# A change to a kernel

A Trainium2 kernel in raw Bass. Each change is traced through the code before it is run; then its result is given, and at the end why.

## The inputs

From the reference program:

~~~python
D_MODEL = 2048
BATCH = 1
SEQ = 256
DEPTH = 2
N_A = DEPTH // 2
N_B = DEPTH - N_A
SSM_WIDTH = D_MODEL
SSM_GROUP = 16
SSM_GROUPS = SSM_WIDTH // SSM_GROUP
SSM_STATE = 64
N_HEADS = 16
N_KV = 4
HPG = N_HEADS // N_KV
HEAD_DIM = D_MODEL // N_HEADS
ATT_WIDTH = N_HEADS * HEAD_DIM
N_BRANCH = 3
CMP_LEN = 32
CMP_STRIDE = 16
SEL_LEN = 64
SEL_TOPK = 16
WINDOW = 512
WIN_QBLOCK = 128
SEL_QCHUNK = 32
SEL_BONUS = 1e3
NEG = -1e30
EPS = 1e-6
DEPTH_2 = 1
GDN_HEADS = 8
GDN_HEAD_DIM = 128
GDN_WIDTH = GDN_HEADS * GDN_HEAD_DIM
GDN_CONV = 4
GDN_CHUNK = 64
MOBA_HEADS = 8
MOBA_HEAD_DIM = 128
MOBA_WIDTH = MOBA_HEADS * MOBA_HEAD_DIM
MOBA_BLOCK = 256
MOBA_TOPK = 3
MOBA_Q_CHUNK = 16
REL_BUCKETS = 32
REL_MAX_DIST = 2048
D_FF = ((8 * D_MODEL // 3 + 255) // 256) * 256
PROJ_SPLITS = (GDN_WIDTH,) * 4 + (GDN_HEADS,) * 2 + (MOBA_WIDTH,) * 3 + (D_MODEL,) * 2
D_PROJ = sum(PROJ_SPLITS)
RMS_EPS = 1e-6
NEG_INF = -1e30
_drawn_inputs = setup_inputs
def setup_inputs(seed=0):
    out = dict(first_inputs(seed))
    for name, value in second_inputs(seed + 1).items():
        if name != "x":
            out[name + "_2"] = value
    return out
def setup_inputs(seed=0):
    import zlib
    import numpy as np
    out = dict(_drawn_inputs(seed))
    spreads = {}
    factors = {'norm_g': 8.0,
     'mod_b': 8.0,
     'ssm_lam_re': 8.0,
     'ssm_b_glu': 8.0,
     'kv_norm_g': 8.0,
     'kv_mod_b': 8.0,
     'cmp_pe': 8.0,
     'cmp_b1': 8.0,
     'cmp_b2': 26.499,
     'q_norm_w_2': 6.084,
     'k_norm_w_2': 5.703}
    for name, (base, spread) in spreads.items():
        noise = np.random.default_rng([zlib.crc32(name.encode()), seed]).standard_normal(out[name].shape)
        drawn = base * np.exp(spread * noise) if base else spread * noise
        out[name] = __import__('jax').numpy.asarray(drawn.astype(out[name].dtype))
    for name, factor in factors.items():
        out[name] = (out[name] * factor).astype(out[name].dtype)
    return out
~~~

## The kernel

This version passes the check below. Parts that the changes do not touch are left out, as marked.

~~~python
import math
from contextlib import ExitStack
import numpy as np
import concourse.bass as bass
import concourse.mybir as mybir
F32 = mybir.dt.float32
ALU = mybir.AluOpType
ACT = mybir.ActivationFunctionType
AX_X = mybir.AxisListType.X
ds = bass.ds
P = 128
T = 256
TT = T // P
D = 2048
KD = D // P
QUARTER = KD // 4
RING = 4
SLOT_COLS = 256
SLOT = KD * SLOT_COLS
# ... lines 20 to 22 left out
HEADS, KV, HPG, DH = 16, 4, 4, 128
# ... lines 24 to 41 left out
for _name, _n in COLS:
    COL[_name] = (sum(n for _, n in COLS[:len(COL)]), _n)
NCOLS = sum(n for _, n in COLS)
# ... lines 45 to 47 left out
for _name, _n in CONSTS:
    CON[_name] = (sum(n for _, n in CONSTS[:len(CON)]), _n)
NCON = sum(n for _, n in CONSTS)
# ... lines 51 to 53 left out
for _name, _n in ORDER:
    BASE[_name] = sum(n for _, n in ORDER[:len(BASE)])
COUNT = dict(ORDER)
MIXED = ("u", "z", "glu", "out", "kv", "q")
DENSE = {n: 0 if n == "mod0" else c // 2 if n in MIXED else c for n, c in ORDER}
PBASE = {n: sum(DENSE[m] for m, _ in ORDER[:k]) for k, (n, _) in enumerate(ORDER)}
PAIRS = {"mod0": 0} | {n: 8 + 4 * k for k, n in enumerate(MIXED)}
ROWS = ("mod0", "z")
LATE = [("zc", 8), ("zs", 16), ("o", 8), ("gdn", 12), ("za", 4), ("qb", 4), ("kb", 4), ("vb", 4),
        ("ga", 8), ("gb", 4), ("gb2", 4), ("bra", 8), ("brb", 8), ("out2", 8)]
LRING = 3
LBASE = {n: sum(c for _, c in LATE[:k]) for k, (n, _) in enumerate(LATE)}
LCOUNT = dict(LATE)
LSLOTS = sum(c for _, c in LATE)
EARLY = sum(n for _, n in ORDER)
SPLIT = {"zc": range(8), "o": range(1, 8), "ga": range(1, 8), "gb": range(4), "gb2": range(4),
         "bra": range(1, 8), "brb": (1, 2, 3, 5, 6), "out2": range(1, 8)}
SPLITS = [(n, k) for n, _ in LATE if n in SPLIT for k in SPLIT[n]]
SPLIT_INDEX = {x: m for m, x in enumerate(SPLITS)}
ACTED = ("zc", "ga", "gb", "gb2")
ACT_BASE = {n: sum(len(SPLIT[m]) for m in ACTED[:k]) for k, n in enumerate(ACTED)}
MODS_FIRST = ("out", "kv", "q")
TURNS = {n: 4 * k for k, n in enumerate(m for m in MIXED if m not in ROWS)}
def build(nc, t):
    ctx = ExitStack()
    with ctx:
# ... lines 80 to 84 left out
        xT = sb("xT", [P, KD, T])
        hT = sb("hT", [P, KD, T])
# ... lines 87 to 94 left out
        w_gate = sb("w_gate", [P, KD, 48])
        w_beta = sb("w_beta", [P, KD, 16])
# ... lines 97 to 100 left out
        c_act = sb("c_act", [P, KD])
        mod = sb("mod", [P, 128])
        gain = sb("gain", [P, KD])
# ... lines 104 to 107 left out
        def B(k, lo=0, n=4096):
            return arena[:, 4096 * k + lo:4096 * k + lo + n]
        def tiles(ap):
            return ap.rearrange("p (j n) -> p j n", n=T)
# ... lines 112 to 157 left out
        def stream_mixed(sp, name, src, mod_src):
            with sp.Fori(0, COUNT[name] // 8) as i:
                def rows(p):
                    for x, (n, r) in enumerate(mod_slots(name, i, p)):
                        load(sp, n, r, mod_src(i, 2 * PAIRS[name] + 2 * p + x))
                for p in range(2):
                    if name in MODS_FIRST:
                        rows(p)
                    for k in (2 * p, 2 * p + 1):
                        n, r = place(name, i, k)
# ... lines 168 to 170 left out
        def tiles_of(name, count=SLOT):
            view = t["t_" + name]
            def src(i, k):
                from_ = view[k:k + 1] if isinstance(i, int) and i == 0 else view[ds(4 * i + k, 1)]
                return (lambda slot: slot[:, 0:count]), from_.rearrange("o p n -> (o p) n")
            return src
        def steps(eng, name, body, count=None):
            count = DENSE[name] if count is None else count
            if count // 4 > 1:
                with eng.Fori(0, count // 4) as i:
                    for k in range(4):
                        body(i, k)
            else:
                for k in range(count - count % 4):
                    body(0, k)
            for k in range(count - count % 4, count):
                body(0, k)
        def place(name, i, k):
# ... lines 189 to 193 left out
        def slot_ready(pe, name, i, k):
            n, r = place(name, i, k)
# ... lines 196 to 198 left out
        def dense(pe, name, act, kd=KD, ready=None):
            def body(i, k):
                s = slot_ready(pe, name, i, k)
                w = ring[:, s, :].rearrange("p (j n) -> p j n", n=SLOT_COLS)
# ... lines 203 to 218 left out
        def dense_slot(pe, name, i, k, act, ready=None):
            s = slot_ready(pe, name, i, k)
            w = ring[:, s, :].rearrange("p (j n) -> p j n", n=SLOT_COLS)
            for f in range(2):
                for j in range(KD):
                    if ready and f == 0 and j % QUARTER == 0:
                        pe.wait_ge(ready[0], ready[1] + j // QUARTER + 1)
                    last = nc.tensor.matmul(bank[s][:, T * f:T * f + T], w[:, j, P * f:P * f + P], act[:, j, :],
                                            start=j == 0, stop=j == KD - 1)
            last.then_inc(products, 1)
        def dense_piece(s, act, first, count):
            w = ring[:, s, :].rearrange("p (j n) -> p j n", n=SLOT_COLS)
            for m in range(first, first + count):
                f, j = m // KD, m % KD
                last = nc.tensor.matmul(bank[s][:, T * f:T * f + T], w[:, j, P * f:P * f + P], act[:, j, :],
                                        start=j == 0, stop=j == KD - 1)
            if first + count == 2 * KD:
                last.then_inc(products, 1)
        def dense_rows(pe, name, act):
            def body(i, k):
                s = slot_ready(pe, name, i, k)
                w = ring[:, s, :].rearrange("p (j n) -> p j n", n=SLOT_COLS)
                for f in range(TT):
                    for j in range(KD):
                        last = nc.tensor.matmul(bank[s][:, T * f:T * f + T], act[:, j, P * f:P * f + P], w[:, j, :],
                                                start=j == 0, stop=j == KD - 1)
# ... lines 245 to 248 left out
        MOD_BANK = {n: 2 + k % 2 for k, n in enumerate(TURNS)}
        def mod_pair(dve, name, i, k):
# ... lines 251 to 255 left out
            for j in range(KD):
                at = slice(SLOT_COLS * j, SLOT_COLS * j + SLOT_COLS)
# ... lines 258 to 262 left out
                if j < KD - 1:
# ... lines 264 to 287 left out
        def mod_rows(n, out):
            w = ring[:, n % RING, :].rearrange("p (j n) -> p j n", n=SLOT_COLS)
            for a in range(KD // 4):
                for q in range(4):
                    j = 4 * a + q
                    last = nc.tensor.matmul(out[32 * q:32 * q + 32, :], c_act[:, j:j + 1].to_broadcast([P, 32]), w[:, j, :],
                                            start=a == 0, stop=a == KD // 4 - 1)
# ... lines 295 to 299 left out
        def product_ready(act, name, i, k):
            act.wait_ge(products, 4 * i + PBASE[name] + k + 1)
            act.wait_ge(params_in, 16 * N_PARAMS)
            n, r = place(name, i, k)
# ... lines 304 to 325 left out
        def pe_mean_square(pe, sq):
            pe.wait_ge(sq_ready, 1)
            for j in range(KD):
                last = nc.tensor.matmul(A(0, 0, T), ones[:], sq[:, T * j:T * j + T], start=j == 0, stop=j == KD - 1)
            last.then_inc(ms_ready, 1)
        sq_sum = [W[:, 1024:1536], W[:, 1536:2048]]
        def pool_squares(pool, name):
# ... lines 333 to 339 left out
            def body(i, k):
                pool.wait_ge(sq_ready, 4 * i + first + k + 1)
                for n, room in enumerate(rooms):
                    x = sq_sum[n].rearrange("p (f n) -> p f n", f=2)
                    nc.gpsimd.tensor_tensor(x, x, tiles(room)[:, ds(8 * i + 2 * k, 2), :], ALU.add)
                pool.drain().then_inc(sum_ready, 1)
            steps(pool, name, body, 8)
        SUMS = {"out": 1, "o": 2, "out2": 3}
        sum_ready = sem("sum_ready")
        def pe_residual(pe, name, act):
            dense(pe, name, act)
            pe.wait_ge(sum_ready, 8 * SUMS[name])
            for n in range(1 if SQUARES[name][2] is None else 2):
                for f in range(2):
                    last = nc.tensor.matmul(A(n, 0, T), ones[:], sq_sum[n][:, T * f:T * f + T], start=f == 0, stop=f == 1)
            last.then_inc(ms_ready, 1)
        def act_residual(act, name, dst, k):
            first, sq, sq_gain = SQUARES[name]
            o = COL["final_g"][0]
            def body(i, k):
                s = product_ready(act, name, i, k)
                at = ds(8 * i + 2 * k, 2)
                to, from_ = dst[:, at, :], bank[s][:].rearrange("p (f n) -> p f n", f=2)
                if name == "out":
                    to = to.rearrange("p f (c s) -> p f s c", s=2)
                    from_ = bank[s][:].rearrange("p (f s c) -> p f s c", f=2, s=2)
                nc.scalar.activation(to, from_, ACT.Copy).then_inc(slot_free[s], 1)
                loop_wait(act, x_ready, 4 * i + first + k + 1)
                last = nc.scalar.activation(tiles(sq)[:, at, :], xT[:, at, :], ACT.Square)
                if sq_gain is not None:
                    for f in range(2):
                        at = 2 * k + f
                        last = nc.scalar.activation(tiles(sq_gain)[:, ds(8 * i + at, 1), :].rearrange("p o n -> p (o n)"),
                                                    xT[:, ds(8 * i + at, 1), :].rearrange("p o n -> p (o n)"), ACT.Square,
                                                    scale=cols[:, ds(8 * i + o + at, 1)])
# ... lines 375 to 384 stand in the diff
            for n in range(1 if SQUARES[name][2] is None else 2):
                for f in range(2):
                    last = nc.tensor.matmul(A(n, 0, T), ones[:], sq_sum[n][:, T * f:T * f + T], start=f == 0, stop=f == 1)
            last.then_inc(ms_ready, 1)
        def act_late_residual(act, name, dst, k):
            first, sq, sq_gain = SQUARES[name]
            o = COL["final_g"][0]
            def squares_of(s):
                loop_wait(act, x_ready, first + s + 1)
                last = nc.scalar.activation(two_tiles(tiles(sq), s), two_tiles(xT, s), ACT.Square)
                if sq_gain is not None:
                    for j in (2 * s, 2 * s + 1):
                        last = nc.scalar.activation(tiles(sq_gain)[:, j, :], xT[:, j, :], ACT.Square,
                                                    scale=cols[:, o + j:o + j + 1])
                last.then_inc(sq_ready, 1)
            for s in range(LCOUNT[name]):
                if s in SPLIT[name]:
                    late_keep(act, name, s)
                else:
                    late_drain(act, name, s, two_tiles(dst, s))
                if s:
                    squares_of(s - 1)
            squares_of(LCOUNT[name] - 1)
            act_root(act, k)
        def dve_late_residual(dve, name, x, t_all, out, gate):
            for s in range(LCOUNT[name]):
                if s == 0:
                    dve_half_sums(dve, quarters(x), t_all)
                    dve.drain().then_inc(halves_ready, 1)
                else:
                    dve_last_sum(dve, name, s)
                if s + 1 < LCOUNT[name]:
# ... lines 417 to 419 left out
                wait_out(dve, LBASE[name] + s)
# ... lines 421 to 448 left out
        def dve_residual(dve, name, out, gate):
            def body(i, k):
                if name in TURNS and k % 2 == 0:
                    mod_pair(dve, name, i, k // 2)
                n, r = place(name, i, k)
# ... lines 454 to 470 left out
        late_raw = [ring[:, (EARLY + q) % RING, :] for q in range(LRING)]
        late_spare = ring[:, (EARLY + LRING) % RING, :]
        late_in = [sem(f"late_in{q}") for q in range(LRING)]
        late_done = sem("late_done")
# ... lines 475 to 486 left out
        def wait_stage_out(eng, name):
            n = LBASE[name] + LCOUNT[name] - 1
            wait_out(eng, n - 1)
            wait_out(eng, n)
        def late_bank(n):
            return bank[2 * (n % 2)], bank[2 * (n % 2) + 1]
        def late_half(name):
            return 4 if name in ("bra", "brb") else 8
        def late_load(sp, name, k, count=SLOT):
            n = LBASE[name] + k
            if n < LRING:
                wait_early(sp, (EARLY + n) % RING)
            else:
                sp.wait_ge(late_done, n - LRING + 1)
            sp.dma_start(late_raw[n % LRING][:, 0:count], t["t_" + name][k]).then_inc(late_in[n % LRING], 16)
        def late_stream(sp, name, first=0, last=None):
            for k in range(first, LCOUNT[name] if last is None else last):
                late_load(sp, name, k, 512 * late_half(name))
        def late_ready(pe, n):
            pe.wait_ge(late_in[n % LRING], 16 * (n // LRING + 1))
            if n < 2:
                for s in (2 * n, 2 * n + 1):
                    wait_early(pe, s)
            else:
                wait_out(pe, n - 2)
        def late_plain(pe, name, k, act, first=0, count=None, ready=None, rows=False):
            n, kd = LBASE[name] + k, 2 * late_half(name)
            out = late_bank(n)[0]
            if first == 0:
                late_ready(pe, n)
            w = late_raw[n % LRING][:, 0:SLOT_COLS * kd].rearrange("p (j n) -> p j n", n=SLOT_COLS)
            end = 2 * kd if count is None else first + count
            for x in range(first, end):
                f, j = x // kd, x % kd
                if ready and f == 0 and j % QUARTER == 0:
                    pe.wait_ge(ready[0], ready[1] + j // QUARTER + 1)
                if rows:
                    last = nc.tensor.matmul(out[:, T * f:T * f + T], act[:, j, P * f:P * f + P], w[:, j, :],
                                            start=j == 0, stop=j == kd - 1)
                else:
                    last = nc.tensor.matmul(out[:, T * f:T * f + T], w[:, j, P * f:P * f + P], act[:, j, :],
                                            start=j == 0, stop=j == kd - 1)
            if end == 2 * kd:
                last.then_inc(late_done, 1)
        def late_weights(name, k):
            n, half = LBASE[name] + k, late_half(name)
            return late_raw[n % LRING][:, 0:512 * half].rearrange("p (j a f n) -> p a f j n", a=2, f=2, n=P)
# ... lines 534 to 546 left out
        def late_split(pe, name, k, x, t_all, halves, first=0, count=None):
            n, m, half = LBASE[name] + k, SPLIT_INDEX[name, k], late_half(name)
            w, (s1, s2) = late_weights(name, k), late_two_sums(name, k)
            t1, t2, t3, t4 = t_all
            one, two = late_bank(n)
            if first == 0:
                late_ready(pe, n)
            end = 7 * half if count is None else first + count
            for step in range(first, end):
# ... lines 556 to 573 left out
                if step == 7 * half - 1:
                    last.then_inc(late_done, 1)
        def late_keep(act, name, k):
            n, m = LBASE[name] + k, SPLIT_INDEX[name, k]
            loop_wait(act, late_first, m + 1)
            nc.scalar.copy(join_keep[n % 2], late_bank(n)[0][:, 0:P]).then_inc(late_kept, 1)
        def late_drain(act, name, k, to, func=ACT.Copy, scale=1.0, rows=False):
            n = LBASE[name] + k
            loop_wait(act, late_done, n + 1)
            nc.scalar.activation(to, late_bank(n)[0][:].rearrange("p (f n) -> p f n", f=2), func,
                                 scale=scale).then_inc(late_out[n % 2], 1)
        def late_act(act, name, k, x, func):
            act.wait_ge(params_in, 16 * N_PARAMS)
            wait_out(act, LBASE[name] + k)
# ... lines 588 to 590 left out
        def dve_sums(dve, name, k, parts=(0, 1)):
            v, m = nc.vector, SPLIT_INDEX[name, k]
            n = LBASE[name] + k
            w, (s1, s2) = late_weights(name, k), late_two_sums(name, k)
            if 0 in parts:
                if m == 0:
                    wait_early(dve, (EARLY + LRING) % RING)
                dve.wait_ge(late_in[n % LRING], 16 * (n // LRING + 1))
                if m > 1:
                    old, at = SPLITS[m - 2]
                    dve.wait_ge(late_done, LBASE[old] + at + 1)
# ... lines 602 to 612 left out
        def dve_join(dve, name, k, to):
            v, n, m = nc.vector, LBASE[name] + k, SPLIT_INDEX[name, k]
            one, two = late_bank(n)
# ... lines 616 to 620 left out
            dve.wait_ge(late_done, n + 1)
# ... lines 622 to 630 left out
        def dve_half_sums(dve, x, t_all, parts=(0, 1, 2, 3)):
            v = nc.vector
            t1, t2, t3, t4 = t_all
            def over(out, a, b):
                ends = {0}
                for x_ in (out, b):
                    lengths = [piece.shape[1] for piece in pieces(x_)]
                    ends |= {sum(lengths[:q + 1]) for q in range(len(lengths))}
# ... lines 639 to 656 left out
        h_quarters = quarters(hT[:])
        zc_halves = four(B(5), 8)
        o_halves = four(hT[:].rearrange("p j n -> p (j n)"), 8)
# ... lines 660 to 664 left out
        bra_halves = four(hT[:].rearrange("p j n -> p (j n)")[:, 0:2048], 4)
        brb_halves = four(hT[:].rearrange("p j n -> p (j n)")[:, 2048:4096], 4)
# ... lines 667 to 684 left out
        def act_start(act):
# ... lines 686 to 688 left out
            nc.scalar.activation(c_act[:], col("c"), ACT.Silu).then_inc(c_ready, 1)
# ... lines 690 to 695 left out
        ROW_STAGE = [W[:, SLOT_COLS * k:SLOT_COLS * k + SLOT_COLS] for k in range(2)]
        FIRST_TURNED = 8
        def pe_mod0(pe):
# ... lines 699 to 701 left out
            for n in range(COUNT["mod0"]):
# ... lines 703 to 705 left out
                mod_rows(n, bank[n % 2][:, 0:SLOT_COLS])
# ... lines 707 to 715 left out
        def act_mod0(act):
            for n in range(COUNT["mod0"]):
# ... lines 718 to 720 left out
                nc.scalar.copy(ROW_STAGE[n % 2], bank[n % 2][:, 0:SLOT_COLS]).then_inc(slot_free[n % RING], 1)
# ... lines 722 to 728 left out
        def dve_norm0(dve):
            nc.vector.scalar_tensor_tensor(gain[:], SC0, 1.0, col("norm_g", 0, 16), ALU.add, ALU.mult)
            x4 = xT[:].rearrange("p j (c s) -> p j s c", s=2)
            h4 = hT[:].rearrange("p j (s c) -> p j s c", s=2)
            r4 = rstd[:].rearrange("p (o c s) -> p o s c", o=1, s=2).to_broadcast([P, QUARTER, 2, P])
            for q in range(4):
# ... lines 735 to 737 left out
                for j in range(QUARTER * q, QUARTER * q + QUARTER):
                    last = nc.vector.tensor_scalar(hT[:, j, :], hT[:, j, :], gain[:, j:j + 1], SH0[:, j:j + 1],
# ... lines 740 to 742 left out
        u_all, z_all = tiles(B(0)), tiles(B(1))
        hflat = hT[:].rearrange("p j n -> p (j n)")
# ... lines 745 to 750 left out
        MS, ZC = xflat[:, 2048:3072], xflat[:, 3072:4096]
# ... lines 752 to 906 left out
        def z_place(b):
            m = b // 2
            i, k = m // 4, m % 4
            n, r = place("z", i, k)
# ... lines 911 to 913 left out
        def act_ssm(act):
# ... lines 915 to 917 left out
            for b in range(SBLOCKS):
# ... lines 919 to 922 left out
                if b % 2:
# ... lines 924 to 929 left out
                    nc.scalar.copy(rstd[:], bank[3][:, 0:SLOT_COLS]).then_inc(slot_free[row % RING], 1)
            finish(SBLOCKS - 1)
            act.drain()
            nc.scalar.activation(B(1), B(1), ACT.Silu).then_inc(z_kept, 1)
        def pe_ssm(pe):
# ... lines 935 to 944 left out
            def outputs(b):
# ... lines 946 to 950 left out
                zc, zs = planes(ZC), planes(ZS)
# ... lines 952 to 954 left out
                for m, (c, z, r) in enumerate(((CA_RE, zc, 0), (CA_RE, zs, 1), (CA_IM, zs, 0), (CA_IM, zc, 1))):
# ... lines 956 to 958 left out
                for m, (c, z, r) in enumerate(((C_RE, zc, 0), (C_RE, zs, 1), (C_IM, zs, 0), (C_IM, zc, 1))):
# ... lines 960 to 965 left out
            for b in range(SBLOCKS):
# ... lines 967 to 973 left out
                dense_piece(n % RING, hT, KD * (b % 2), KD)
                if b % 2 == 0:
                    if m:
                        old, old_turn = row_place(m - 1)
                        wait_free(pe, old + RING, old_turn)
# ... lines 979 to 981 left out
                    mod_rows(row, bank[3][:, 0:SLOT_COLS])
# ... lines 983 to 1054 left out
        def act_glu(act):
            s_all = tiles(B(2))
# ... lines 1057 to 1080 left out
        q_all = tiles(B(0))
        zn = arena[:, 4096:4 * 4096].rearrange("p (j n) -> p j n", n=T)
# ... lines 1083 to 1108 left out
        att_ready = sem("att_ready")
        def dve_norm1(dve):
            dve_rstd(dve, 1)
            dve_modulated(dve, tiles(B(0)), col("kv_norm_g"), KSC, KSH)
            dve_mods(dve, "kv")
            dve_modulated(dve, hT[:], col("norm_g", 16, 16), SC1, SH1)
        def act_kv(act):
            drain_to(act, "kv", tiles(B(4)))
            def body(i, k):
                s = product_ready(act, "kvrow", i, k)
                nc.scalar.copy(v_row[:, k // 2, :, SLOT_COLS * (k % 2):SLOT_COLS * (k % 2) + SLOT_COLS],
# ... lines 1120 to 1129 left out
        def pe_cmp(pe):
            pe.wait_ge(cmp_ready, 1)
            for k in range(2):
                s = slot_ready(pe, "cmp", 0, k)
                for l in range(CMP_LEN):
                    x = cmp_in[k][l // 16].rearrange("p (h a l) -> p h a l", h=KV, l=16)
                    x = x[:, :, l // 16:l // 16 + NCMP, l % 16]
                    last = nc.tensor.matmul(bank[s][:, 0:60].rearrange("p (h a) -> p h a", h=KV),
# ... lines 1138 to 1141 left out
            for h in range(KV):
# ... lines 1143 to 1152 left out
            act.wait_ge(cmp_out, 1)
            nc.scalar.activation(kcT, A(1, 0, 60), ACT.Identity, bias=col("cmp_b2", 0, 1)).then_inc(kc_kept, 1)
        def dve_cmp(dve):
            dve.wait_ge(cmp_out, 1)
            nc.vector.tensor_tensor(vcr.rearrange("p (h d) -> p h d", h=KV),
                                    A(2)[0:NCMP].rearrange("p (h d) -> p h d", h=KV),
                                    rep(cmp_b2r, KV), ALU.add).then_inc(vc_kept, 1)
        def pe_gates(pe):
            for f in range(TT):
                for j in range(KD):
                    last = nc.tensor.matmul(A(3, 48 * f, 48), hT[:, j, P * f:P * f + P], w_gate[:, j, :],
                                            start=j == 0, stop=j == KD - 1)
            last.then_inc(gates_ready, 1)
        def act_gates(act):
            act.wait_ge(gates_ready, 1)
            nc.scalar.activation(small[:, 0:96], A(3, 0, 96), ACT.Sigmoid).then_inc(gates_kept, 1)
        def two_tiles(x, s):
            return x[:, 2 * s:2 * s + 2, :]
        def act_zc(act):
            for s in range(LCOUNT["zc"]):
                late_keep(act, "zc", s)
                late_act(act, "zc", s, two_tiles(zn, s), ACT.Silu)
        def dve_zc(dve):
            dve_half_sums(dve, h_quarters, zc_halves)
            dve.drain().then_inc(halves_ready, 1)
            dve_sums(dve, "zc", 0)
            for s in range(LCOUNT["zc"]):
                dve_last_sum(dve, "zc", s)
                if s + 1 < LCOUNT["zc"]:
                    dve_sums(dve, "zc", s + 1)
# ... lines 1183 to 1202 stand in the diff
                loop_wait(act, o_used, ATT * g + 1)
                nc.scalar.copy(qg, q_all[:, ds(4 * g, 4), :])
                for b in range(2):
                    nc.scalar.copy(vg[:, b], v_row[:, b, :, ds(P * g, P)])
                nc.scalar.copy(vcg, vcr[:, ds(P * g, P)]).then_inc(group_staged, 1)
                for u, (b, f) in enumerate(UNITS):
                    nk = NCMP if b == "cmp" else P * (f + 1)
                    act.wait_ge(s_shifted, ATT * g + u + 1)
                    nc.scalar.activation(PP[:, 0:4 * nk], SS[:, 0:4 * nk], ACT.Exp).then_inc(e_ready, 1)
                    gate_drain(g, u, 0)
                    act.wait_ge(pT_ready, ATT * g + u + 1)
                    if b == "cmp":
                        last = nc.scalar.copy(PT[0:NCMP, 0:512], A(2)[0:NCMP])
                    else:
                        last = nc.scalar.copy(PT[:, 0:512 * (f + 1)], aux[:, 1024:1024 + 512 * (f + 1)])
                    last.then_inc(pT_kept, 1)
# ... lines 1219 to 1225 stand in the diff
                        nk, keys = NCMP, kcT[:, ds(NCMP * g, NCMP)]
                    else:
                        nk, keys = P * (f + 1), (KS, KW)[b][:, ds(T * g, P * (f + 1))]
                    for h in range(HPG):
                        last = nc.tensor.matmul(aux[:, nk * h:nk * h + nk], qg[:, h, P * f:P * f + P], keys,
                                                start=True, stop=True)
                    last.then_inc(s_ready, 1)
                def fill(done, count):
# ... lines 1234 to 1240 stand in the diff
                pe.wait_ge(group_staged, g + 1)
                scores(0)
                for u, (b, f) in enumerate(UNITS):
# ... lines 1244 to 1249 stand in the diff
                        for h in range(HPG):
                            last = nc.tensor.transpose(A(2)[0:NCMP, P * h:P * h + P], PP[:, nk * h:nk * h + nk], ident)
                    else:
                        for kt in range(f + 1):
                            for h in range(HPG):
                                at = nk * h + P * kt
                                last = nc.tensor.transpose(A(2 + kt, P * h, P), PP[:, at:at + P], ident)
                    last.then_inc(pT_ready, 1)
                    if u + 1 < ATT:
# ... lines 1259 to 1264 stand in the diff
                    else:
                        for kt in range(f + 1):
                            last = nc.tensor.matmul(A(2), vg[:, b, kt, :], PT[:, 512 * kt:512 * kt + 512],
                                                    start=kt == 0, stop=kt == f)
                    last.then_inc(o_ready, 1)
        def dve_attend(dve):
            v = nc.vector
            dve.wait_ge(gates_kept, 1)
            wait_acted(dve, "zc", LCOUNT["zc"] - 1)
            v.nop().then_inc(o_used, 1)
            for g in range(KV):
                def heads(x, u):
                    n = 4 * (NCMP if UNITS[u][0] == "cmp" else P * (UNITS[u][1] + 1))
                    return x[:, 0:n].rearrange("p (h n) -> p h n", h=4)
                def shifted(u):
                    b, f = UNITS[u]
                    mask = cst("cmp_neg", NCMP * f, NCMP) if b == "cmp" else cst("causal", P - P * f, P * (f + 1))
                    s3 = heads(SS, u)
                    dve.wait_ge(s_ready, ATT * g + u + 1)
                    v.tensor_tensor(s3, heads(aux, u), rep(mask, 4), ALU.add)
                    dve.drain()
                    v.reduce_max(mx, s3, AX_X)
                    dve.drain()
                    v.tensor_tensor(s3, s3, bc(mx, s3.shape[2]), ALU.subtract).then_inc(s_shifted, 1)
                def weights(u):
                    b, f = UNITS[u]
                    br = 0 if b == "cmp" else b + 1
                    p3 = heads(PP, u)
                    dve.wait_ge(e_ready, ATT * g + u + 1)
                    v.reduce_sum(rc, p3, AX_X)
                    dve.drain()
                    v.reciprocal(rc, rc)
                    dve.drain()
                    v.tensor_tensor(rc, rc, gates[:, f, ds(4 * g + HEADS * br, 4)], ALU.mult)
                    dve.drain()
                    last = v.tensor_tensor(p3, p3, bc(rc, p3.shape[2]), ALU.mult)
                    if b == "cmp":
                        dve.drain()
                        last = v.tensor_tensor(p3, p3, rep(cst("cmp_one", NCMP * f, NCMP), 4), ALU.mult)
                    last.then_inc(p_ready, 1)
                shifted(0)
                for u, (b, f) in enumerate(UNITS):
                    weights(u)
                    if u + 1 < ATT:
                        shifted(u + 1)
                    br = 0 if b == "cmp" else b + 1
                    if br and f == 0:
                        n = LBASE["zs"] + 4 * g + 2 * br - 1
                        wait_out(dve, n - 1)
                        wait_out(dve, n)
                    dve.wait_ge(o_ready, ATT * g + u + 1)
                    z = zn[:, ds(4 * g + HEADS * br, 4), P * f:P * f + P]
                    v.tensor_tensor(z, z, A(2).rearrange("p (h n) -> p h n", h=4), ALU.mult).then_inc(o_used, 1)
                for br in (1, 2):
# ... lines 1319 to 1325 stand in the diff
        conv = arena[:, 2 * 4096:2 * 4096 + 6144].rearrange("p (j n) -> p j n", n=T)
        za = tiles(B(1, 2048, 2048))
        qk = conv[:, 0:16, :]
        lg = small[:, 0:32].rearrange("p (t n) -> p t n", t=TT)
        beta, gdec, gcum, glast, ebeta, edec = (small[:, 32 + 16 * k:48 + 16 * k].rearrange("p (t h) -> p t h", t=TT)
                                                for k in range(6))
        sp_a, sp_b = (small[:, 128 + 16 * k:144 + 16 * k].rearrange("p (t h) -> p t h", t=TT) for k in range(2))
        ea = small[:, 160:168]
        egl = small[:, 168:200]
        Gb, betab = B(5, 0, 2048), B(5, 2048, 2048)
        decay = Gb
        wide = [B(4, 0, 2048), B(4, 2048, 2048)]
        EGb = B(3, 2048, 2048)
        at_all = B(4, 0, 2048).rearrange("p (h t n) -> p h t n", h=GH, t=TT)
        o_all = tiles(B(4, 2048, 2048))
        st = [B(3, 2048 + 256 * k, 256) for k in range(8)]
        kh, vh = st[1], st[2]
        LT = E[:, 0:1024].rearrange("p (h t n) -> p h t n", h=GH, t=TT)
        Tsol = E[:, 1024:2048].rearrange("p (c n) -> p c n", c=16)
        Lsys = B(5).rearrange("p (j i) -> p j i", i=CH)
        tmp_solve = W[:, 0:1024]
        red = W[:, 1024:1040]
        conv_ready = sem("conv_ready")
        hsq_ready = sem("hsq_ready")
        hms_ready = sem("hms_ready")
        hms_kept = sem("hms_kept")
        qk_ready = sem("qk_ready")
        lg_ready = sem("lg_ready")
        lg_kept = sem("lg_kept")
        beta_ready = sem("beta_ready")
# ... lines 1356 to 1387 left out
        def dve_final0(dve):
# ... lines 1389 to 1400 left out
            dve_modulated(dve, hT[:], gain[:], None, None, rstd2)
# ... lines 1402 to 1405 left out
        def pe_beta(pe):
            for f in range(TT):
                for j in range(KD):
                    last = nc.tensor.matmul(A(3, 16 * f, 16), hT[:, j, P * f:P * f + P], w_beta[:, j, :],
                                            start=j == 0, stop=j == KD - 1)
# ... lines 1411 to 1421 left out
        def act_raw(act, s):
            if s >= 4:
                act.wait_ge(conv_ready, s // 2 - 1)
            late_drain(act, "gdn", s, raw[s // 2 % 2][:, 2 * (s % 2):2 * (s % 2) + 2, :])
        def dve_conv(dve, it):
            v = nc.vector
            n = LBASE["gdn"] + 2 * it + 1
# ... lines 1429 to 1441 left out
        def act_conv(act, it):
            act.wait_ge(conv_ready, it + 1)
            x = conv[:, 4 * it:4 * it + 4, :]
            last = nc.scalar.activation(x, x, ACT.Silu)
            if it < 4:
# ... lines 1447 to 1449 left out
                last = nc.scalar.activation(tiles(squares[it % 2]), x, ACT.Square)
# ... lines 1451 to 1468 left out
        def dve_qk(dve, it):
# ... lines 1470 to 1476 left out
            v.tensor_tensor(x, x, tiles(roots[it % 2]), ALU.mult)
# ... lines 1478 to 1561 left out
        def pe_heads(pe, heads):
            pe.wait_ge(qk_ready, 4)
            for h in heads:
# ... lines 1565 to 1632 left out
        ga_all = tiles(B(5))
        o_bank = A(1, 256, T)
        def act_scan(act):
            def body(h):
# ... lines 1637 to 1645 left out
                for m, x in enumerate((ebeta, edec, beta)):
# ... lines 1647 to 1656 left out
                else:
                    late_drain(act, "ga", 0, two_tiles(ga_all, 0), ACT.Sigmoid)
# ... lines 1659 to 1669 left out
        def pe_scan(pe):
            def body(h):
                done = 0
                def fill(plain, split):
# ... lines 1674 to 1676 left out
                    else:
                        late_plain(pe, "ga", h, hT, done, plain)
# ... lines 1679 to 1716 left out
        def dve_scan(dve):
# ... lines 1718 to 1722 left out
            for h in range(GH):
# ... lines 1724 to 1734 left out
                if h == 1:
                    dve.wait_ge(late_done, LBASE["ga"] + 1)
# ... lines 1737 to 1820 left out
        yb_all = tiles(B(4, 0, 2048))
        gb_all = tiles(B(3))
# ... lines 1823 to 1855 left out
        def act_qkb(act):
            act.wait_ge(conv_ready, 6)
            for name, dst in (("qb", tiles(B(0, 0, 2048))), ("kb", tiles(B(0, 2048, 2048)))):
                for s in range(LCOUNT[name]):
                    late_drain(act, name, s, two_tiles(dst, s))
            for s in range(LCOUNT["vb"]):
                late_drain(act, "vb", s, vb_row[:, :, SLOT_COLS * s:SLOT_COLS * s + SLOT_COLS])
# ... lines 1863 to 1870 left out
        MB0 = ATT * KV
        def act_moba(act):
            for u, (g, f) in enumerate(MB):
# ... lines 1874 to 1882 left out
        def pe_moba(pe):
            pe.wait_ge(qkb_ready, 1)
            pe.wait_ge(norm_used, 3)
            q3, k3 = tiles(B(0, 0, 2048)), tiles(B(0, 2048, 2048))
            for u, (g, f) in enumerate(MB):
# ... lines 1888 to 1910 left out
        def dve_moba(dve):
            v = nc.vector
            for u, (g, f) in enumerate(MB):
# ... lines 1914 to 1935 left out
        def pe_mix(pe):
            for name, s in MIXES:
# ... lines 1938 to 1940 left out
                else:
                    late_plain(pe, name, s, x)
# ... lines 1943 to 1946 left out
        def dve_mix(dve):
            v = nc.vector
            ga, gb, x, y = tiles(B(5)), gb_all, tiles(B(0)), tiles(B(2))
            dve_join(dve, "gb2", 3, two_tiles(gb_all, 7))
            for name, s in MIXES:
                n = LBASE[name] + s
                if s in SPLIT[name]:
                    dve_last_sum(dve, name, s)
                if s == 0:
                    if name == "bra":
                        dve.wait_ge(late_done, LBASE["bra"])
# ... lines 1958 to 1971 left out
                else:
                    dve.wait_ge(late_done, n + 1)
                    v.tensor_tensor(two_tiles(to, s), late_bank(n)[0][:].rearrange("p (f n) -> p f n", f=2),
# ... lines 1975 to 1980 left out
        HALF = KD // 2
# ... lines 1982 to 1985 left out
        ffn_slot = [late_raw[(LSLOTS + k) % LRING] for k in range(FRING)]
# ... lines 1987 to 2013 left out
        def sp_ffn(sp):
# ... lines 2015 to 2017 left out
            for n in range(FRING):
                sp.wait_ge(late_done, LSLOTS - LRING + n + 1)
# ... lines 2020 to 2033 left out
        def pe_products(n, pair, half, x, halves, begins=True, ends=True):
            w, (s1, s2, s3, s4), (x1, x2, x3, x4) = weights(n, half), sums(n, half), halves
            first, second = bank[2 * pair], bank[2 * pair + 1]
            for out, group in ((first, ((w[:, 0, 0], x[0][0]), (w[:, 1, 0], x[1][0]), (s2, x2))),
                               (second, ((s1, x1), (s3, x3), (s4, x[1][1]), (w[:, 1, 1], x4)))):
                for q, (a, b) in enumerate(group):
# ... lines 2040 to 2045 left out
        def pe_ffn(pe):
            for n in range(PLAIN):
                pe.wait_ge(f_in[n], 16)
                w = ffn_slot[n].rearrange("p (j n) -> p j n", n=SLOT_COLS)
                for f in range(2):
                    for j in range(KD):
                        if n == 0 and f == 0 and j % QUARTER == 0:
                            pe.wait_ge(h_ready, 16 + j // QUARTER + 1)
                        last = nc.tensor.matmul(bank[2 * n][:, T * f:T * f + T], w[:, j, P * f:P * f + P], hT[:, j, :],
                                                start=j == 0, stop=j == KD - 1)
# ... lines 2056 to 2080 left out
        def act_ffn(act):
            act.wait_ge(f_done, 1)
            nc.scalar.activation(hid_tiles[:, 0:2, :], bank[0][:].rearrange("p (f n) -> p f n", f=2),
                                 ACT.Silu).then_inc(f_act, 1)
            act.wait_ge(f_done, 2)
            nc.scalar.copy(f_up, bank[2][:]).then_inc(f_act, 1)
            with act.Fori(0, LOOPS_GU) as i:
                for r in range(6):
                    n = PLAIN + r
                    act_keep(act, n % 2, 6 * i + r + 1, 6 * i + n + 1)
                    if r % 2 == 0:
                        loop_wait(act, f_out, 6 * i + n + 1)
                        nc.scalar.activation(f_gate, f_gate, ACT.Silu).then_inc(f_act, 1)
# ... lines 2094 to 2145 left out
        def dve_ffn_start(dve):
            dve.wait_ge(late_done, LSLOTS)
# ... lines 2148 to 2179 left out
        def _(sp):
# ... lines 2181 to 2193 left out
            for name in ("zc", "zs", "o", "gdn", "za"):
                late_stream(sp, name)
            sp_solve(sp)
            for name in ("qb", "kb", "vb"):
                late_stream(sp, name)
            sp_solved(sp)
            for name in ("ga", "gb"):
                late_stream(sp, name)
            sp_bias(sp)
            for name in ("gb2", "bra", "brb", "out2"):
                late_stream(sp, name)
            sp_ffn(sp)
            for q in range(4):
                at = slice(QUARTER * q, QUARTER * q + QUARTER)
                sp.wait_ge(x_ready, 1 + 3 * 8 + QUARTER // 2 * (q + 1))
                sp.dma_start(t["out"][:, at, :], xT[:, at, :]).then_inc(stored, 16)
            sp.wait_ge(stored, 16 * 4)
        @block.tensor
        def _(pe):
            pe_mean_square(pe, B(2))
            pe_mod0(pe)
            dense(pe, "u", hT, ready=(h_ready, 0))
            pe_ssm(pe)
            pe.wait_ge(y_kept, SBLOCKS)
            dense(pe, "glu", u_all)
            pe.wait_ge(glu_ready, 4)
            pe_residual(pe, "out", tiles(B(2)))
            dense(pe, "kv", tiles(B(0)), ready=(h_ready, 4))
            dense_rows(pe, "kvrow", tiles(B(0)))
            pe_cmp(pe)
            dense(pe, "q", hT, ready=(h_ready, 8))
            pe_gates(pe)
# ... lines 2226 to 2232 stand in the diff
                if s == 1:
                    pe_beta(pe)
                if s == 3:
                    pe_beta_cum(pe)
                    pe_beta_wide(pe, 0)
                if s == 4:
                    pe_beta_wide(pe, 1)
                if s == 5:
                    pe.wait_ge(bcast_kept, 2)
                    pe_qk_squares(pe, 0)
                    pe_qk_squares(pe, 1)
                if s == 7:
                    pe_qk_squares(pe, 2)
                if s == 8:
                    pe_qk_squares(pe, 3)
                if s == 9:
                    pe.wait_ge(hms_kept, 8)
                    pe_heads(pe, range(0, 4))
                if s == 10:
                    pe_heads(pe, range(4, 6))
                if s == 11:
                    pe_heads(pe, range(6, 8))
            for name in ("za", "qb", "kb", "vb"):
                for s in range(LCOUNT[name]):
                    late_plain(pe, name, s, hT, rows=name == "vb")
            pe_scan(pe)
            for s in range(LCOUNT["gb"]):
                first = 0
                if s == 3:
# ... lines 2262 to 2268 left out
                elif s < 3:
# ... lines 2270 to 2275 left out
            pe_late_residual(pe, "out2", tiles(B(0)), o_halves, OUT2_H)
            pe_ffn(pe)
        @block.scalar
        def _(act):
# ... lines 2280 to 2287 left out
            act_residual(act, "out", tiles(B(3)), 1)
# ... lines 2289 to 2294 left out
            act_late_residual(act, "o", tiles(B(2)), 2)
            act_final0(act)
            for s in range(LCOUNT["gdn"]):
# ... lines 2298 to 2322 left out
            for s in range(LCOUNT["za"]):
                late_drain(act, "za", s, two_tiles(za, s), ACT.Silu)
# ... lines 2325 to 2328 left out
            for s in range(1, LCOUNT["gb"]):
# ... lines 2330 to 2334 left out
            act_late_residual(act, "out2", tiles(B(2)), 3)
# ... lines 2336 to 2344 left out
        def _(dve):
# ... lines 2346 to 2359 left out
            dve_residual(dve, "out", tiles(B(3)), GT0)
# ... lines 2361 to 2366 left out
            dve_late_residual(dve, "o", tiles(B(1)), o_halves, tiles(B(2)), GT1)
# ... lines 2368 to 2388 left out
            dve_late_residual(dve, "out2", tiles(B(0)), o_halves, tiles(B(2)), None)
            dve_ffn_start(dve)
            dve_rstd(dve, 4)
            dve_modulated(dve, hT[:], col("ffn_g"), None, None)
# ... lines 2393 to 2421 left out
def ring_tiles(x, w_qg, w_in, kv):
    def cut(w):
        return w.reshape(-1, P, w.shape[1] // SLOT_COLS, SLOT_COLS).transpose(2, 1, 0, 3).reshape(w.shape[1] // SLOT_COLS, P, -1)
    def part(w, first, name):
        return cut(w[:, first:first + SLOT_COLS * (COUNT | LCOUNT)[name]])
    z_first = D + 48
    zs = cut(w_qg[:, z_first + D:z_first + 3 * D])
    return {
# ... lines 2430 to 2435 left out
        "zs": zs.reshape(2, 4, 2, P, SLOT).swapaxes(0, 1).reshape(16, P, SLOT),
# ... lines 2437 to 2440 left out
        "gu": np.stack([cut(x["w_ffn_gate_2"][0]), cut(x["w_ffn_up_2"][0])], 1).reshape(2 * (FF // SLOT_COLS), P, SLOT),
        "down": cut(x["w_ffn_down_2"][0]),
    }
def lay_out(x):
# ... lines 2445 to 2469 left out
    def rows(w):
        return w.reshape(KD, P, -1).swapaxes(0, 1).reshape(P, -1)
    out = {
        "cols": np.concatenate([packed[n] for n, _ in COLS], 1), "con": con, "eye": eye, "onehot": onehot, "flips": flips,
        "xT": x["x"][0].T.reshape(KD, P, T).swapaxes(0, 1),
# ... lines 2475 to 2485 left out
def program(nc, arrays):
    t = {n: nc.dram_tensor("in_" + n, a.shape, F32, kind="ExternalInput").ap() for n, a in arrays.items()}
    t |= {n: nc.dram_tensor(n, s, F32, kind="Internal").ap() for n, s in SCRATCH.items()}
    t["out"] = nc.dram_tensor("out_0", (P, KD, T), F32, kind="ExternalOutput").ap()
# ... lines 2490 to 2499 left out
~~~

## The check

Each version is built for the chip and then run in the instruction-level simulator with its race detector on. The run must end, and the outputs must be finite and agree with the reference within bounds. A version can fail by a data race, a semaphore race, a deadlock, NaN or inf, wrong values, a read of memory that it has not written, or a refusal by the build. The simulator fills memory that was never written with NaN and refuses most reads of bytes that still belong to an earlier tile.

## Change 1, to the kernel above

~~~diff
--- before.py
+++ after.py
@@ -375,10 +375,29 @@
                 last.then_inc(sq_ready, 1)
             steps(act, name, body)
             act_root(act, k)
+        def pe_o_first(pe, act, first, count):
+            n = LBASE["o"]
+            w = late_raw[n % LRING][:].rearrange("p (j n) -> p j n", n=SLOT_COLS)
+            out = late_bank(n)[0]
+            old = KD - HPG
+            order = [(f, j) for heads in (range(old), range(old, KD)) for f in range(2) for j in heads]
+            if first == 0:
+                late_ready(pe, n)
+                pe.wait_ge(att_ready, KV - 1)
+            for m in range(first, first + count):
+                f, j = order[m]
+                if m == 2 * old:
+                    pe.wait_ge(att_ready, KV)
+                last = nc.tensor.matmul(out[:, T * f:T * f + T], w[:, j, P * f:P * f + P], act[:, j, :],
+                                        start=m == 0, stop=m == 2 * KD - 1)
+            if first + count == 2 * KD:
+                last.then_inc(late_done, 1)
         def pe_late_residual(pe, name, act, t_all, at):
             for s in range(LCOUNT[name]):
                 if s in SPLIT[name]:
                     late_split(pe, name, s, quarters(act), t_all, (at, at))
+                elif name == "o":
+                    pe_o_first(pe, act, O_AHEAD, 2 * KD - O_AHEAD)
                 else:
                     late_plain(pe, name, s, act)
             pe.wait_ge(sum_ready, 8 * SUMS[name])
@@ -1183,20 +1202,29 @@
                 dve_join(dve, "zc", s, two_tiles(zn, s))
         UNITS = [("cmp", 0), ("cmp", 1), (0, 0), (0, 1), (1, 0), (1, 1)]
         ATT = len(UNITS)
-        FILL0, FILL = 10, [(12, 4), (12, 4), (18, 4), (22, 4), (16, 4), (18, 0)]
-        ENDS = {}
-        _done = FILL0
-        for _u, _pieces in enumerate(FILL):
-            for _place, _count in enumerate(_pieces):
-                for _slot in range(_done // (2 * KD), (_done + _count) // (2 * KD)):
-                    ENDS[_slot] = (_u, _place)
-                _done += _count
+        FILL0 = 10
+        FILLS = [[(12, 4), (12, 4), (18, 4), (22, 4), (14, 4), (18, 2)]] * (KV - 1)
+        FILLS += [[(10, 4), (10, 4), (12, 4), (18, 4), (16, 4), (0, 0)]]
+        O_FILL = (20, 4)
+        O_AHEAD = sum(O_FILL)
+        ENDS = []
+        for _fill in FILLS:
+            _done, _ends = FILL0, {}
+            for _u, _pieces in enumerate(_fill):
+                for _place, _count in enumerate(_pieces):
+                    for _slot in range(_done // (2 * KD), (_done + _count) // (2 * KD)):
+                        _ends[_slot] = (_u, _place)
+                    _done += _count
+            ENDS.append(_ends)
         def act_attend(act):
+            def gate_slot(s):
+                at = 4 * (s // 4) + HEADS * (1 + s % 4 // 2) + 2 * (s % 2)
+                late_drain(act, "zs", s, zn[:, at:at + 2, :], ACT.Silu)
             def gate_drain(g, u, place):
                 for k in range(4):
-                    if ENDS[k] == (u, place):
-                        at = 4 * g + HEADS * (1 + k // 2) + 2 * (k % 2)
-                        late_drain(act, "zs", 4 * g + k, zn[:, at:at + 2, :], ACT.Silu)
+                    if 4 * g + k + 1 < LCOUNT["zs"] and ENDS[g][k] == (u, place):
+                        gate_slot(4 * g + k + 1)
+            gate_slot(0)
             act.drain()
             act.wait_ge(vc_kept, 1)
             for g in range(KV):
@@ -1219,7 +1247,9 @@
                     gate_drain(g, u, 1)
         def pe_attend(pe):
             pe.wait_ge(kc_kept, 1)
+            late_plain(pe, "zs", 0, hT)
             for g in range(KV):
+                FILL = FILLS[g]
                 def scores(u):
                     b, f = UNITS[u]
                     if b == "cmp":
@@ -1234,7 +1264,7 @@
                     while count:
                         k, first = done // (2 * KD), done % (2 * KD)
                         n = min(count, 2 * KD - first)
-                        late_plain(pe, "zs", 4 * g + k, hT, first, n)
+                        late_plain(pe, "zs", 4 * g + k + 1, hT, first, n)
                         done, count = done + n, count - n
                 fill(0, FILL0)
                 done = FILL0
@@ -1244,6 +1274,8 @@
                     nk = NCMP if b == "cmp" else P * (f + 1)
                     fill(done, FILL[u][0])
                     done += FILL[u][0]
+                    if (g, u) == (KV - 1, ATT - 1):
+                        pe_o_first(pe, tiles(B(1)), 0, O_FILL[0])
                     pe.wait_ge(p_ready, ATT * g + u + 1)
                     pe.wait_ge(o_used, ATT * g + u + 1)
                     if b == "cmp":
@@ -1259,6 +1291,8 @@
                         scores(u + 1)
                     fill(done, FILL[u][1])
                     done += FILL[u][1]
+                    if (g, u) == (KV - 1, ATT - 1):
+                        pe_o_first(pe, tiles(B(1)), O_FILL[0], O_FILL[1])
                     pe.wait_ge(pT_kept, ATT * g + u + 1)
                     if b == "cmp":
                         last = nc.tensor.matmul(A(2), vcg, PT[0:NCMP, 0:512], start=True, stop=True)
@@ -1319,7 +1353,7 @@
                     dve.drain()
                     z = zn[:, ds(4 * g, 4), :]
                     v.tensor_tensor(z, z, zn[:, ds(4 * g + HEADS * br, 4), :], ALU.add)
-            dve.drain().then_inc(att_ready, 1)
+                dve.drain().then_inc(att_ready, 1)
         raw = [tiles(B(0, 1024 * k, 1024)) for k in range(2)]
         squares = [B(0, 2048 + 1024 * k, 1024) for k in range(2)]
         roots = [B(1, 1024 * k, 1024) for k in range(2)]
@@ -2226,7 +2260,6 @@
             for s in range(LCOUNT["zc"]):
                 late_split(pe, "zc", s, h_quarters, zc_halves, (ZC_H, ZC_H))
             pe_attend(pe)
-            pe.wait_ge(att_ready, 1)
             pe_late_residual(pe, "o", tiles(B(1)), o_halves, O_H)
             for s in range(LCOUNT["gdn"]):
                 late_plain(pe, "gdn", s, hT, ready=(h_ready, 12) if s == 0 else None)
~~~

### Trace

1. The hunks in order.
   - New `pe_o_first`: stage `o` slot 0 (n = 24), bank[0], `late_raw[0]`, waits on `att_ready`, increment of `late_done`.
   - `pe_late_residual`: calls it for `o` with (24, 8).
   - Fill tables: `FILLS` and `ENDS` per group, plus `O_FILL` and `O_AHEAD`.
   - `gate_slot`/`gate_drain`: shifted by one zs slot, with slot 0 drained before the loop.
   - `pe_attend`: zs slot 0 in full first, fills use `4 * g + k + 1`, and two `pe_o_first` calls at (3, 5).
   - `dve_attend`: `att_ready` rises once per group.
   - Main PE body: `pe.wait_ge(att_ready, 1)` removed.

2. Counts. Groups 0 to 2: 10+16+16+22+26+18+20 = 128 = 4 slots of 32 matmuls. Group 3: 10+14+14+16+22+20+0 = 96 = 3 slots. With slot 0 first, this gives 1+12+3 = 16 zs slots, n = 8..23. `ENDS[3]` has no key 3. Is it read? `4 * g + k + 1 < LCOUNT["zs"]` is 16 < 16, false, and short-circuits first.

3. Places where slots end.
   - Groups 0 to 2, running sums 22,26 / 38,42 / 60,64 / 86,90 / 104,108 / 126,128: k0 at (1,0), k1 at (2,1), k2 at (4,0), k3 at (5,1).
   - Group 3, sums 20,24 / 34,38 / 50,54 / 72,76 / 92,96: k0 at (1,0), k1 at (3,0), k2 at (4,1).
   - The zero-count pieces give an empty range, so no key is overwritten.

4. Addresses. `gate_slot(s)` with s = 4: 4+16+0 = 20, the group 1 branch 1 tiles 20:22. s = 7: 4+32+2 = 38. s = 15: 12+32+2 = 46, up to tile 48, the end of `zn`. This matches the old formula `4*g + HEADS*(1+k//2) + 2*(k%2)`. Slot 4g+4 is written during group g, but DVE's readers there touch 4g+16..19 and 4g+32..35 only, so the ranges stay disjoint.

5. Does zs slot 0 start too early? PE's `late_ready(8)` waits for `late_in[2]` and `wait_out(pe, 6)`, so bank[0]/bank[1] have left zc slot 6. n = 9 waits for n = 7, which DVE joins in `dve_zc` before it attends. n = 10 waits for n = 8, which `gate_slot(0)` drains before Act's first attention wait. Act's wait there is `late_done` 9, met by PE before it needs any group signal. The new early write goes to `zn` tiles 16:18, the start of B(2); zc work shown is in tiles 0:16 and B(5). Some temporaries' places are in lines left out.

6. Could the PE/Act/DVE ring close at branch 2 of group 3? DVE at u = 4 waits for n = 22 and n = 23 before its multiply. n = 23 ends in `fill(done, FILL[4][1])`. To get there PE needs p_ready(4) (DVE `weights(4)`, already issued) and `o_used` 23 (unit 3's multiply, already done). It then transposes, issues scores(5) and the fill. DVE's preceding `shifted(5)` needs only those scores. Act's `gate_drain(3, 4, 1)` follows its PT copy, which needs only pT_ready(4). No arrow returns to DVE's blocked multiply, so the wait is met.

7. The same for groups 0 to 2: slots 4g+2 and 4g+3 drain at (2,1) and (4,0), both before Act waits for pT_ready(4). Branch 1 at u = 2 needs slot 4g+1, drained at (1,0). Bank reuse: k3 starts in (4,0) and needs k1, drained at (2,1). The next group's k1 starts in (1,0) and needs the former k3, drained at (5,1). All are ahead in Act's order.

8. Semaphore `late_out[0]`: DVE increments for zc 6, then Act for zs 0. Are they ordered? Act's increment follows `late_done` 9, produced by matmuls issued after PE waited for n = 6. They are ordered. `late_done` has PE alone as its incrementer, and slots still finish in n order, since zs 15 ends at (3,4,1) before `o` begins at (3,5).

9. The first `o` piece. At (3,5), before p_ready, `late_ready(24)` needs `late_in[0]` at 16·9 = 144. SP loads n = 24 once `late_done` >= 22, meaning n = 21 (zs 13, done at (3,1,0)); `late_stream` for `o` follows zs directly. `wait_out(pe, 22)` is zs 14, drained at (3,3,0). Neither waits for unit 5. `att_ready >= 3` comes at the end of group 2, which DVE passed before group 3.

10. Which heads are read? `old` = 12. Pieces are m = 0..19 and 20..23: f = 0 over j 0..11, then f = 1 over j 0..11. Those are tiles 0..11 of B(1), complete after groups 0 to 2. DVE in group 3 writes tiles 12..15 of B(1). The ranges do not meet. `dve.drain().then_inc(att_ready, 1)` in the g loop comes after both additions, so it covers their completion. The remaining call begins at m = 24 = 2*old, exactly where `pe.wait_ge(att_ready, KV)` stands, and j 12..15 follow. The removed wait is thereby replaced.

11. PSUM flags. Only m = 0 has `start`. It clears the bits of all of bank[0] on all four quadrants. At m = 12 the f = 1 columns have clear bits, so the product overwrites; later ones add. A second `start` at m = 12 would have cleared f = 0's bits while that group is open, the hazard which the Trainium skill's page "PSUM — Partial Sum Buffer" describes; it gives this single-start form as valid for disjoint columns. f = 0 never gets `stop`, which that page says has no observable effect on hardware. The interleaved transposes and attention products go to A(...)/aux, the scores to aux, so bank[0]'s bits stay. Sum order per output is still j = 0..15, with values unchanged.

12. Collisions: the last engine to read bank[0] is Act for n = 22, finished by `wait_out`. The n = 23 drain uses bank[2]. Act then reads bank[0] after `late_done` 25, which follows m = 31.

13. Removed wait, other effects. Act's drain of `o` slot 0 writes B(2), which DVE read in its final additions. `late_done` 25 implies `att_ready` 4, so the order holds. DVE's `o_halves` overwrite hT after the last unit's `o_ready`; the last zs matmul on hT came before it on PE, whose matmuls complete in program order. The `o` pieces read B(1) only, so hT has no new late reader. Other waiters on `att_ready` or users of `FILL` in left-out lines cannot be checked.

14. Names: `O_AHEAD` is defined in the enclosing build before the bodies run; `FILL` is assigned at the top of each g trip before use. `elif name == "o"` is reached only for s = 0, since `SPLIT["o"]` is 1..7. Operands are the same shapes as in `late_plain`.

15. Weighing: no fault follows from the printed lines. The riskiest new access is PE's early read of B(1) with single-start accumulation in bank[0]. It is closed by `pe.wait_ge(att_ready, KV - 1)`, the per-group drain, and the wait for KV at m = 24. The residual risk is in unseen users of B(2) or of the semaphore. The forecast is that the version passes.

Verdict before the run: it passes the check (chance of passing: 88 in 100).

### Result

The version passed the check. It also gave the right result on a Trainium2 chip.

## Why change 1 passed

A near version deadlocked:

~~~text
DeadlockException: Deadlock detected!
simulate(): machine quiescent with 8 timeline(s) still parked — deadlock:
  Core 0: ACT waits for PE, PE waits for DVE, DVE waits for ACT.
  The program has branches, so an instruction said to be still to come may never run.
  Core 0: ACT is stuck at I-11686 (TensorCopy, kernel.py:1239): pT_ready (Sem177) is 23 and must be >= 24. PE I-5972 (Matmult, kernel.py:1280) would add 1, but comes 8 instructions after I-5964, where PE is stuck; 4 more instructions would add to it.
[cut]
~~~

From that version to this one (the hunks that bear on the fault; 2 others are left out):

~~~diff
--- before.py
+++ after.py
@@ -1201,5 +1205,7 @@
         FILL0 = 10
         FILLS = [[(12, 4), (12, 4), (18, 4), (22, 4), (14, 4), (18, 2)]] * (KV - 1)
-        FILLS += [[(8, 4), (8, 4), (10, 4), (16, 4), (8, 4), (14, 2)]]
+        FILLS += [[(10, 4), (10, 4), (12, 4), (18, 4), (16, 4), (0, 0)]]
+        O_FILL = (20, 4)
+        O_AHEAD = sum(O_FILL)
         ENDS = []
         for _fill in FILLS:
@@ -1269,4 +1275,6 @@
                     fill(done, FILL[u][0])
                     done += FILL[u][0]
+                    if (g, u) == (KV - 1, ATT - 1):
+                        pe_o_first(pe, tiles(B(1)), 0, O_FILL[0])
                     pe.wait_ge(p_ready, ATT * g + u + 1)
                     pe.wait_ge(o_used, ATT * g + u + 1)
@@ -1284,4 +1292,6 @@
                     fill(done, FILL[u][1])
                     done += FILL[u][1]
+                    if (g, u) == (KV - 1, ATT - 1):
+                        pe_o_first(pe, tiles(B(1)), O_FILL[0], O_FILL[1])
                     pe.wait_ge(pT_kept, ATT * g + u + 1)
                     if b == "cmp":
~~~

The tight place is the last group's gate stage. At u = 4 of group 3, DVE runs `wait_out(dve, n - 1)` and `wait_out(dve, n)` with n = 8 + 12 + 4 - 1 = 23, the last zs slot, before it multiplies. PE must therefore finish that slot before its own waits on `p_ready` and `o_used` for u = 5.

The row `[(10, 4), (10, 4), (12, 4), (18, 4), (16, 4), (0, 0)]` does so. The count reaches 92 and then 96 within u = 4, so slot 23 ends at (4, 1), and Act drains it before its wait for pT_ready 24.

The near version's row ended `(8, 4), (14, 2)`: 76, 80, 94, 96. Slot 23 then ended at (5, 1), behind PE's waits for 24. Those need DVE's `weights(5)` and its multiply for u = 4, and that multiply waited for Act's drain of 23. Act stood at `pT_ready` 23, needing 24, the transposes of u = 5. This is the printed cycle ACT, PE, DVE. That PE stood at `p_ready` and DVE at the drain of 23 is likely, since the message prints only Act's semaphore.

The rule comes from the code: the waits form a circle. The freed places of u = 5 now carry `o` matmuls, which no waiter of that unit needs.

The trace in hindsight. The forecast was right. Step 6 decided it, with the ends counted in step 3: slot 23 ends at (4, 1), so DVE's wait at u = 4 is met. The recounts of 128, 96, 144 and 22 hold.

Step 4 is false where it says DVE's readers "touch 4g+16..19 and 4g+32..35 only": the cmp units and the final additions also touch 4g..4g+3. Slot 4g+4 writes 4g+20 and 4g+21, so the ranges stay disjoint.

Steps 5 and 8 rest partly on left-out zc join and `wait_out` lines, and step 13 leaves other `att_ready` waiters open. The passing simulator run settles these for the check, and the correct chip run shows no harm there.

To carry over. When filler matmuls are moved among attention units, recount in which unit each slot ends. Check that any slot another engine awaits before unit u's multiply ends ahead of PE's waits for unit u + 1.
